# A change to a kernel

A Trainium2 kernel in raw Bass. Each change is traced through the code before it is run; then its result is given, and at the end why.

## The inputs

From the reference program:

~~~python
D_MODEL = 1024
BATCH = 1
SEQ = 256
DEPTH = 2
SSM_GROUPS = 32
SSM_GROUP_CH = 16
SSM_WIDTH = SSM_GROUPS * SSM_GROUP_CH
SSM_STATE = 64
DT_MIN = 0.001
DT_MAX = 0.1
N_HEADS = 8
HEAD_DIM = 64
ATTN_WIDTH = N_HEADS * HEAD_DIM
MOBA_BLOCK = 256
MOBA_TOPK = 3
Q_BLOCK = 128
ROPE_THETA = 10000.0
D_IN = SSM_WIDTH + 3 * ATTN_WIDTH + 2 * D_MODEL
N_GROUPS = 4
EXPERTS_PER_GROUP = 8
N_EXPERTS = N_GROUPS * EXPERTS_PER_GROUP
EXPERT_TOPK = 2
D_EXPERT = 512
EXPERT_ROWS = 256
NORM_EPS = 1e-6
kernel_name = "hybrid_s5_moba_hmoe_trunk"
~~~

The reference program's inputs, by name, type and shape:

~~~text
x: float32 [1, 256, 1024]
norm1_g: float32 [2, 1024]
w_in: float32 [2, 1024, 4096]
ssm_a_re: float32 [2, 32, 64]
ssm_a_im: float32 [2, 32, 64]
ssm_log_dt: float32 [2, 32]
ssm_b_re: float32 [2, 32, 64, 16]
ssm_b_im: float32 [2, 32, 64, 16]
ssm_c_re: float32 [2, 32, 16, 64]
ssm_c_im: float32 [2, 32, 16, 64]
ssm_d: float32 [2, 512]
w_glu: float32 [2, 512, 2048]
q_norm_g: float32 [2, 64]
k_norm_g: float32 [2, 64]
w_attn: float32 [2, 512, 1024]
w_out: float32 [2, 1024, 1024]
norm2_g: float32 [2, 1024]
router_w_group: float32 [2, 1024, 4]
router_b_group: float32 [2, 4]
router_w_expert: float32 [2, 1024, 32]
router_b_expert: float32 [2, 32]
w_gate_up: float32 [2, 32, 1024, 1024]
w_down: float32 [2, 32, 512, 1024]
~~~

## The kernel

This version passes the check below. Parts that the changes do not touch are left out, as marked.

~~~python
import math
from contextlib import ExitStack
import numpy as np
import concourse.bass as bass
from concourse import mybir
F32 = mybir.dt.float32
I32 = mybir.dt.int32
U32 = mybir.dt.uint32
ALU = mybir.AluOpType
ACT = mybir.ActivationFunctionType
AX = mybir.AxisListType
P = 128
DEPTH = 2
D = 1024
SEQ = 256
NT = SEQ // P
# ... lines 17 to 19 left out
TILES = GROUPS * NSTATE // P
QUADS = TILES // 4
HALF = SEQ // 2
TW = HALF + 1
# ... lines 24 to 35 left out
EXTRA = SEQ // SLOTS
# ... lines 37 to 60 left out
def constants():
    c = np.zeros((P, N_CONST), np.float32)
    def put(name, value):
        a, b = CONST[name]
        c[:, a:b] = value
# ... lines 66 to 72 left out
    ang = np.arange(SEQ, dtype=np.float32)[:, None] * inv[None, :]
# ... lines 74 to 92 left out
class Counted:
    def __init__(self, start, per):
        self.start, self.per, self.n = start, per, 0
    def add(self):
        self.n += 1
    def value(self):
        return self.start + self.n
    def next(self):
        self.add()
        return self.value()
    def close(self):
        assert self.n == self.per, (self.n, self.per)
def trunk(nc, x, norm1_g, w_in, ssm_a_re, ssm_a_im, ssm_log_dt, ssm_b_re, ssm_b_im, ssm_c_re, ssm_c_im,
# ... lines 106 to 111 left out
    def signal(name, times=1, start=0):
        sem = ctx.enter_context(nc.semaphore(name))
        per[sem.name], ahead[sem.name] = times, start
        return sem
    def at(sem, rnd, k):
        return rnd * per[sem.name] + k + ahead[sem.name]
    def counted(sem, rnd):
        return Counted(at(sem, rnd, 0), per[sem.name])
    ps = ctx.enter_context(nc.psum_tensor("ps", [P, 8, 512], F32))[:]
    xs = sb("xs", NT * D).rearrange("p (t d) -> p t d", t=NT)
    hT_all = sb("hT", KC * SEQ)
# ... lines 123 to 190 left out
    pre = a_(2048).rearrange("p (v i t) -> p v i t", v=4, i=4)
# ... lines 192 to 201 left out
    rms_inv = vtok_cols[:, 0:SEQ]
# ... lines 203 to 216 left out
    junk = mix
    oT = hT[:, 0:4]
    a_ = region(9 * SLOT)
    b_lhs_cols = a_(2048)
    c_lhs_cols = a_(1536)
    cosT = a_(TILES * TW).rearrange("p (i t) -> p i t", i=TILES)
    sinT = a_(TILES * TW).rearrange("p (i t) -> p i t", i=TILES)
    edge = a_(32).rearrange("p (q r i) -> p q r i", q=QUADS, r=2)
    b_lhs = b_lhs_cols.rearrange("p (r o q s) -> p r o q s", r=2, o=2, q=QUADS)
    c_lhs = c_lhs_cols.rearrange("p (v q s) -> p v q s", v=3, q=QUADS)
    b_raw = b_lhs_cols[:, 0:512].rearrange("p (r i h) -> p r i h", r=2, i=TILES)
    c_raw = b_lhs_cols[:, 512:1024].rearrange("p (r q s) -> p r q s", r=2, q=QUADS)
    a_ = region(10 * SLOT + 3 * D)
    xT = xs.rearrange("p t (h c s) -> p t h c s", h=2, c=4)[:, :, 0]
    ybuf = xs.rearrange("p t (h n) -> p t h n", h=2)[:, :, 1]
    back = route_cols.rearrange("p (t s) -> p t s", t=NT)
    match = a_(256)
    pick = match
    backT = a_(256).rearrange("p (t s) -> p t s", t=NT)
    act_buf = rope_cols
    ffT = a_(512).rearrange("p (c s) -> p c s", c=4)
    x_rows = hT_all.rearrange("p (t k q) -> p t k q", t=NT, k=KC)
    x_cols = xs.rearrange("p t (q k) -> p t k q", k=KC)
    act_rows = ffT
    a_ = region(7 * SLOT)
    ov_sel = a_(OV_BLOCKS * NJ).rearrange("p (b j) -> p b j", b=OV_BLOCKS)
    ov_tmp = a_(OV_BLOCKS * NJ).rearrange("p (b j) -> p b j", b=OV_BLOCKS)
    ov_on, ov_cum, ov_v = a_(NJ), a_(NJ), a_(NJ)
    ov_at = a_(OV_BLOCKS)
    const_in, x_in = signal("const_in", 16), signal("x_in", 32)
    layer_in = signal("layer_in", 5 * 16)
    rows_in, setup_in, dt_in = signal("rows_in", 5 * 16), signal("setup_in", 6 * 16), signal("dt_in", 16)
    first_u = [signal(f"first_u{i}", 16) for i in range(2)]
    front_loads = [3, 3, 3, 2, 0, 0, 0, 0, 0, 1, 1]
    unit_loads = [UNITS // 2 + 3, UNITS + 2, UNITS + 1, UNITS, UNITS, UNITS - 1, UNITS - 1, UNITS - 1, UNITS - 2, UNITS // 2, 2]
    landed = [signal(f"landed{i}", 16 * (front_loads[i] + unit_loads[i])) for i in range(RING + 2)]
    tail_in = [signal(f"tail_in{n}", TRIO * 16) for n in range(7)]
    freed = signal("freed", 3)
    ov_landed = signal("ov_landed", 16 * 6 * OV_PAIRS)
    front_used = signal("front_used", FRONT_USES)
    unit_used = signal("unit_used", UNIT_STEPS, UNIT_STEPS)
    ov_used = signal("ov_used", 3 * OV_PAIRS, 1)
    stored = signal("stored", 64)
    act_order, std_ready, rstd_ready = signal("act_order"), signal("std_ready"), signal("rstd_ready", 2)
    x_turned, x_act, x_dve, router_ready = signal("x_turned", 4), signal("x_act", 3), signal("x_dve", 2), signal("router_ready")
    mid_std, mid_rstd = signal("mid_std", 2), signal("mid_rstd", 2)
    diag_ready, hT_mm, spread_mm, spread, hT_ready = signal("diag_ready", 2), signal("hT_mm", 4), signal("spread_mm"), signal("spread"), signal("hT_ready", 8)
    u_mm, uT_ready, k_mm = (signal(n) for n in ("u_mm", "uT_ready", "k_mm"))
    q_raw, k_raw, v_raw = (signal(n, 2) for n in ("q_raw", "k_raw", "v_raw"))
    rope_ready, qk_sq, qk_ss, qk_std = signal("rope_ready"), signal("qk_sq", 4), signal("qk_ss", 2), signal("qk_std", 2)
    qk_inv = signal("qk_inv", 2)
    q_roped, k_roped = signal("q_roped", 2), signal("k_roped", 2)
    qk_turned, qT_ready, kT_ready = signal("qk_turned", 2), signal("qT_ready", 2), signal("kT_ready", 2)
    scored, maxed, exped = signal("scored", 3), signal("maxed", 3), signal("exped", 16)
    p_turned, pT_ready, pv_done, o_ready = signal("p_turned", 3), signal("pT_ready", 6), signal("pv_done", 3), signal("o_ready", 3)
    o_turned, oT_ready = signal("o_turned"), signal("oT_ready", 2)
    bu_done, scanned, rotated, carried = signal("bu_done", 8), signal("scanned", 8), signal("rotated", 32), signal("carried", 4)
    saved, y_square = signal("saved", 4), signal("y_square", 16)
    y_done, y_ready, gelu_in, gelu_tanh, z_ready = (signal(n, 16 if n == "gelu_tanh" else 8) for n in ("y_done", "y_ready", "gelu_in", "gelu_tanh", "z_ready"))
    gate_mm, gate_out = signal("gate_mm", 6), signal("gate_out", 8)
    glu_mm, glu_tanh, glu_out = signal("glu_mm", 3), signal("glu_tanh", 4), signal("glu_out", 4)
    ya_mm, mixed = signal("ya_mm", 3), signal("mixed", 4)
    mixT_mm, mixT_act, mixT_dve = signal("mixT_mm", 4), signal("mixT_act", 2), signal("mixT_dve", 2)
    wo_done, x_mid, x_sum, x_new = signal("wo_done", 3), signal("x_mid", 4), signal("x_sum", 4), [signal(f"x_new{t}", 2) for t in range(NT)]
    vec_mm, vec_ready = signal("vec_mm"), signal("vec_ready")
    turn_ready, one_ready, turns_ready, tables_ready = signal("turn_ready"), signal("one_ready", 2), signal("turns_ready", 2), signal("tables_ready")
    sin_ready, half_ready = signal("sin_ready", 2), signal("half_ready", 2)
    f_ready, expanded = signal("f_ready"), signal("expanded", 4)
    bt_mm, ct_mm, b_ready, c_ready = signal("bt_mm"), signal("ct_mm"), signal("b_ready", 4), signal("c_ready", 3)
    logits_mm, group_max, group_exp, top_diff, top_exp = (signal(n, k) for n, k in (
        ("logits_mm", NT), ("group_max", 1), ("group_exp", 2), ("top_diff", 1), ("top_exp", 1)))
    assigned = signal("assigned", NT)
    pos_mm, routed, ov_listed = (signal(n) for n in ("pos_mm", "routed", "ov_listed"))
    spared = signal("spared", 2)
    x_rows_ready = signal("x_rows_ready", 2)
    dve_layer, dve_list = signal("dve_layer", 194), signal("dve_list", 25)
    settled = signal("settled")
    pool_layer = signal("pool_layer", 31)
    def pair_signals(prefix, pairs, gathers):
        s = {}
        s["match"] = signal(prefix + "match", gathers)
        for n in ("gathered", "xT"):
            s[n] = signal(prefix + n, 2 * gathers)
        for n in ("back", "tanh", "silu", "h", "ffT_mm", "backT_mm", "ffT", "backT", "y0_mm", "y0", "y1"):
            s[n] = signal(prefix + n, pairs)
        return s
    main, over = pair_signals("m_", UNITS, UNITS), pair_signals("ov_", OV_PAIRS, OV_PAIRS + 2)
    Y_BANK = (2, 2, 2, 2, 2, 2, 2, 7)
    GATE_BANK = (0, 1, 0, 1, 0, 3, 3, 3)
    GLU_BANK = (4, 6, 4, 6)
    WO_BANK = (4, 6)
    LOGIT_BANK = (4, 0)
    def wide(ap, axis, shape):
        return ap.unsqueeze(axis).to_broadcast([P] + list(shape))
    win_d = w_in.rearrange("l (k p) n -> l p k n", p=P)
    wattn_d = w_attn.rearrange("l (k p) n -> l p k n", p=P)
    wglu_d = w_glu.rearrange("l (k p) n -> l p k n", p=P)
    wout_d = w_out.rearrange("l (k p) n -> l p k n", p=P)
    wgu_d = w_gate_up.rearrange("l e (p k) n -> (l e) p k n", p=P)
    wdn_d = w_down.rearrange("l e (p k) n -> (l e) p k n", p=P)
    U0, V0, GS, GA = 0, D, 2 * D, 3 * D
    def flat(ap):
        return ap.rearrange("o p c n -> (o p) c n")
    def expert_part(index, i):
        if i >= 2 * TRIO:
            return flat(wdn_d[bass.ds(index, 1)])
        return flat(wgu_d[bass.ds(index, 1), :, 4 * (i // TRIO):4 * (i // TRIO) + 4, :])
    block = ctx.enter_context(nc.Block())
    @block.sync
    def _(sp):
        sp.dma_start(const("ident"), consts[:, 0:P]).then_inc(x_in, 16)
        sp.dma_start(xs, x.rearrange("o (t p) d -> p (o t) d", p=P)).then_inc(x_in, 16)
        for l in range(DEPTH):
            one_layer = bass.ds(l, 1)
            def load_rows(i, w, k, c):
                sp.dma_start(wide_slot(i), flat(w[one_layer, :, k:k + 4, c:c + D])).then_inc(landed[i], 16)
            def load_glu(i, k):
                sp.dma_start(slot_cols(i).rearrange("p (k n) -> p k n", k=2),
                             flat(wglu_d[one_layer, :, k:k + 2, :])).then_inc(landed[i], 16)
            def load_layer(dst, src):
                sp.dma_start(dst, src).then_inc(layer_in, 16)
            def load_expert(i, index):
                sp.dma_start(wide_slot(i), expert_part(index, i)).then_inc(landed[i], 16)
            def load_setup(dst, src):
                sp.dma_start(dst, src).then_inc(setup_in, 16)
            if l:
                sp.wait_ge(unit_used, at(unit_used, l, -2))
            if l:
                load_rows(0, win_d, 0, U0)
                load_rows(1, win_d, 4, U0)
            else:
                for i in range(2):
# ... lines 349 to 405 left out
            for n, (part, a, b) in enumerate(((0, 0, 1), (0, 1, 2), (0, 2, 4), (1, 0, 2), (1, 2, 4))):
                if n in (0, 1, 3):
                    sp.wait_ge(freed, at(freed, l, (1, 2, 0, 3)[n]))
                else:
                    sp.wait_ge(unit_used, at(unit_used, l, part + 1))
# ... lines 411 to 413 left out
                for e, index in ((1, duo + 1 if part else second + 1), (0, duo if part else second), (2, second + 2)):
                    load_piece(TRIO * part + e, index, a, 3 if n == 2 and e == 1 else b, landed[TRIO * part + e])
# ... lines 416 to 422 left out
            for part in (1, 2):
                sp.wait_ge(unit_used, at(unit_used, l, 4 + part))
                sp.sem_inc(settled, 1)
                for e in range(2):
                    load_expert(TRIO * part + e, second + e)
            def load_unit(u, home):
                first = l * EXPERTS + (u - 1) * TRIO
                sp.dma_start(wide_slot(home), expert_part(first, 0)).then_inc(landed[home], 16)
                for part in range(3):
                    sp.wait_ge(unit_used, at(unit_used, l, u * 3 + (part - 2)))
                    sp.sem_inc(settled, 1)
                    for e in range(TRIO):
                        if part or e:
                            load_expert(TRIO * part + e, first + e)
# ... lines 437 to 444 left out
            most = sp.value_load(ov_flag[0:1, 0:1], min_val=0, max_val=SEQ)
            with sp.If(most > 0):
# ... lines 447 to 451 left out
                with sp.Fori(0, OV_PAIRS) as i:
                    sp.wait_ge(ov_used, at(ov_used, l, i * 3))
                    for e in range(2):
                        expert = sp.value_load(ov_ids[0:1, bass.ds(i * 2 + e, 1)], min_val=0, max_val=EXPERTS - 1)
                        for part in range(3):
                            slot = TRIO * part + e
# ... lines 458 to 467 left out
            for part in (1, 2):
                sp.wait_ge(unit_used, at(unit_used, l, 3 * (UNITS - 2) + part + 1))
                sp.sem_inc(settled, 1)
                for n, (a, b) in enumerate(((0, 2), (2, 3), (3, 4))):
                    if part == 2 and n == 2:
                        break
                    for e in range(TRIO):
                        load_piece(TRIO * part + e, last + e, a, b, tail_in[3 * part - 3 + n])
            for half in range(2):
                c = slice(512 * half, 512 * half + 512)
# ... lines 478 to 480 left out
        for half in range(2):
            c = slice(512 * half, 512 * half + 512)
# ... lines 483 to 487 left out
    def _(pe):
        def norm(n):
            for k in range(KC):
# ... lines 491 to 495 left out
                for t in range(NT):
                    mm = pe.transpose(ps[:, k // 2, (k % 2) * SEQ + t * P:(k % 2) * SEQ + (t + 1) * P],
# ... lines 498 to 518 left out
                for q in range(QUADS):
                    mm = pe.transpose(ps[:, 2 + r, q * P:(q + 1) * P],
                                      c_exp[:, r, q].rearrange("p g s -> p (g s)"), const("ident"))
            mm.then_inc(ct_mm, 1)
        pe.sem_inc(unit_used, ahead[unit_used.name])
        pe.sem_inc(ov_used, ahead[ov_used.name])
        pe.wait_ge(x_in, 32)
        norm(0)
        setup_vectors(0)
        for l in range(DEPTH):
            def weights(i, turn):
                pe.wait_ge(landed[i], at(landed[i], l, 16 * (turn + 1)))
            def project_u():
                for k in range(KC):
                    pe.wait_ge(hT_ready, at(hT_ready, l, k + 1))
                    if k % 4 == 0 and l:
                        weights(k // 4, 0)
                    elif k % 4 == 0:
                        pe.wait_ge(first_u[k // 4], 16)
                    for c in range(4):
                        mm = pe.matmul(ps[:, 4 + c // 2, (c % 2) * SEQ:(c % 2 + 1) * SEQ],
                                       wide_slot(k // 4)[:, k % 4, c * P:(c + 1) * P], hT[:, k],
                                       start=(k == 0 and c % 2 == 0), stop=(k == KC - 1), skip_group_check=True)
                mm.then_inc(u_mm, 1)
            def spread_rms():
                pe.wait_ge(diag_ready, at(diag_ready, l, 2))
                for t in range(NT):
                    mm = pe.matmul(ps[:, 6, t * P:(t + 1) * P], const("ones"), diag[:, t], start=True, stop=True)
                mm.then_inc(spread_mm, 1)
            def project_qk(which):
                if which == "q":
                    pe.wait_ge(hT_ready, at(hT_ready, l, KC))
                bank, slot, col = {"q": (0, 0, 512), "k": (2, 2, 0)}[which]
                for k in range(KC):
                    if k % 4 == 0:
                        weights(slot + k // 4, 0)
                    for t in range(NT):
                        mm = pe.matmul(ps[:, bank + t], hT[:, k, t * P:(t + 1) * P],
                                       wide_slot(slot + k // 4)[:, k % 4, col:col + 512], start=(k == 0), stop=(k == KC - 1))
                mm.then_inc(k_mm if which == "k" else front_used, 1)
            def project_v(t):
                if t == 0:
                    pe.wait_ge(uT_ready, at(uT_ready, l, 1))
                    pe.wait_ge(vec_ready, at(vec_ready, l, 1))
                for k in range(KC):
                    mm = pe.matmul(ps[:, 6 + t], hT[:, k, t * P:(t + 1) * P], wide_slot(2 + k // 4)[:, k % 4, 512:D],
                                   start=(k == 0), stop=(k == KC - 1))
                if t == NT - 1:
                    mm.then_inc(front_used, 1)
            def scan_input(k):
                half, q = divmod(k, 4)
                if k == 0:
# ... lines 571 to 584 stand in the diff
            def scan_output(k):
                q = k % 4
                if k == 0:
                    pe.wait_ge(c_ready, at(c_ready, l, 3))
                if 1 <= k < 7:
                    pe.wait_ge(y_ready, at(y_ready, l, k))
                pe.wait_ge(rotated, at(rotated, l, 4 * (k + 1)))
                for v in range(4):
                    for j in range(4):
                        mm = pe.matmul(ps[32 * j:32 * j + 32, Y_BANK[k], 0:P],
                                       c_lhs[:, (0, 1, 2, 2)[v], q, 32 * j:32 * j + 32], post[:, v, j],
                                       start=(v == 0), stop=(v == 3), skip_group_check=True)
                mm.then_inc(y_done, 1)
            def turn_heads(w):
                if w == 0:
                    pe.wait_ge(q_roped, at(q_roped, l, 2))
                    pe.wait_ge(gate_out, at(gate_out, l, 5))
                else:
                    pe.wait_ge(k_roped, at(k_roped, l, 2))
                    pe.wait_ge(qT_ready, at(qT_ready, l, 2))
                for t in range(NT):
                    for c in range(4):
                        mm = pe.transpose(ps[:, c // 2, (c % 2) * SEQ + t * P:(c % 2) * SEQ + (t + 1) * P],
                                          raw[:, 2 * w + t, c * P:(c + 1) * P], const("ident"))
                mm.then_inc(qk_turned, 1)
            BATCH = [(0, range(0, 8)), (1, range(0, 4)), (1, range(4, 8))]
            def bank(b):
                return (0, 2, 0)[b]
            def scores(b):
                tile, heads = BATCH[b]
                n = P * (tile + 1)
                if b == 0:
                    pe.wait_ge(gate_out, at(gate_out, l, 5))
                    pe.wait_ge(qT_ready, at(qT_ready, l, 2))
                    pe.wait_ge(kT_ready, at(kT_ready, l, 2))
                if b == 1:
                    pe.wait_ge(y_ready, at(y_ready, l, 7))
                    pe.wait_ge(gate_out, at(gate_out, l, 8))
                if b == 2:
                    pe.wait_ge(o_ready, at(o_ready, l, 1))
                for i, h in enumerate(heads):
                    r = slice(64 * (h % 2), 64 * (h % 2) + 64)
                    mm = pe.matmul(ps[:, bank(b) + h % 2, (i // 2) * n:(i // 2 + 1) * n],
                                   qT[r, h // 2, tile * P:(tile + 1) * P], kT[r, h // 2, 0:n], start=True, stop=True)
                mm.then_inc(scored, 1)
            def turn_probs(b):
                pe.wait_ge(exped, at(exped, l, (8, 12, 16)[b]))
                for j in range(8):
                    mm = pe.transpose(ps[:, bank(b) + j // 4, (j % 4) * P:(j % 4 + 1) * P], probs[:, j * P:(j + 1) * P],
                                      const("ident"))
                mm.then_inc(p_turned, 1)
            def values(b):
                tile, heads = BATCH[b]
                pe.wait_ge(pT_ready, at(pT_ready, l, 2 * (b + 1)))
                for i, h in enumerate(heads):
                    s = (h % 2) * (len(heads) // 2) + i // 2
                    for c in range(tile + 1):
                        j = s * (tile + 1) + c
                        mm = pe.matmul(ps[:, bank(b), i * HD:(i + 1) * HD], probs[:, j * P:(j + 1) * P],
                                       vtok[:, c, h * HD:(h + 1) * HD], start=(c == 0), stop=(c == tile))
                mm.then_inc(pv_done, 1)
            def turn_attention():
                pe.wait_ge(o_ready, at(o_ready, l, 3))
                for t in range(NT):
                    for c in range(4):
                        mm = pe.transpose(ps[:, 2 + c // 2, (c % 2) * SEQ + t * P:(c % 2) * SEQ + (t + 1) * P],
                                          attn[:, t, c * P:(c + 1) * P], const("ident"))
                mm.then_inc(o_turned, 1)
            def gate(j, ks=range(KC)):
                of_attention, u = divmod(j, 4)
                t, half = divmod(u, 2)
                slot = 2 * of_attention
                if u == 0:
                    weights(slot, 1)
                    weights(slot + 1, 1)
                if 0 in ks:
                    if j < 2:
                        pe.wait_ge(b_ready, at(b_ready, l, 4))
                    elif j < 5:
                        pe.wait_ge(gate_out, at(gate_out, l, j - 1))
                    elif j == 5:
                        pe.wait_ge(c_ready, at(c_ready, l, 3))
                    else:
                        pe.wait_ge(gate_out, at(gate_out, l, j))
                for k in ks:
                    mm = pe.matmul(ps[:, GATE_BANK[j]], hT[:, k, t * P:(t + 1) * P],
                                   wide_slot(slot + k // 4)[:, k % 4, 512 * half:512 * half + 512],
                                   start=(k == 0), stop=(k == KC - 1))
                if KC - 1 in ks:
                    mm.then_inc(front_used if u == 3 else gate_mm, 1)
            def attention_project(u):
                t, half = divmod(u, 2)
                if u == 0:
                    pe.wait_ge(oT_ready, at(oT_ready, l, 2))
                    weights(2, 2)
                if u >= 2:
                    pe.wait_ge(mixed, at(mixed, l, u - 1))
                for c in range(4):
                    mm = pe.matmul(ps[:, u % 2], oT[:, c, t * P:(t + 1) * P],
                                   wide_slot(2)[:, c, 512 * half:512 * half + 512], start=(c == 0), stop=(c == 3))
                mm.then_inc(front_used if u == 3 else ya_mm, 1)
            def ssm_project(u, ks=range(4)):
                t, half = divmod(u, 2)
# ... lines 688 to 694 stand in the diff
                        pe.wait_ge(y_ready, at(y_ready, l, 8))
                    else:
                        pe.wait_ge(glu_out, at(glu_out, l, u - 1))
                for k in ks:
                    for w in range(2):
                        mm = pe.matmul(ps[:, GLU_BANK[u] + w], uT[:, k, t * P:(t + 1) * P],
                                       slot_cols(k // 2).rearrange("p (k c n) -> p k c n", k=2, c=2)[:, k % 2, w, 512 * half:512 * half + 512],
                                       start=(k == 0), stop=(k == 3))
                if 3 in ks:
                    mm.then_inc(front_used if u == 3 else glu_mm, 1)
            def turn_mix(t):
                pe.wait_ge(mixed, at(mixed, l, 2 * (t + 1)))
                if t:
                    pe.wait_ge(mixT_act, at(mixT_act, l, t))
                    pe.wait_ge(mixT_dve, at(mixT_dve, l, t))
                for c in range(KC):
                    mm = pe.transpose(ps[:, 2 + c // 4, (c % 4) * P:(c % 4 + 1) * P], mix[:, t, c * P:(c + 1) * P],
                                      const("ident"))
                    if c % 4 == 3:
                        mm.then_inc(mixT_mm, 1)
            def project_out(t, half, ks=range(KC)):
                if half == 0 and 0 in ks:
                    pe.wait_ge(mixT_act, at(mixT_act, l, t + 1))
                    pe.wait_ge(mixT_dve, at(mixT_dve, l, t + 1))
                    pe.wait_ge(glu_out, at(glu_out, l, 3 + t))
                for k in ks:
                    if t == 0 and half == 0 and k % 4 == 0:
                        weights(9 + k // 4, 0)
                    mm = pe.matmul(ps[:, WO_BANK[t] + half], hT[:, k, t * P:(t + 1) * P],
                                   wide_slot(9 + k // 4)[:, k % 4, 512 * half:512 * half + 512], start=(k == 0), stop=(k == KC - 1))
                if KC - 1 in ks:
                    mm.then_inc(front_used if t and half else wo_done, 1)
            def turn_x(t, half):
                pe.wait_ge(x_mid, at(x_mid, l, 2 * t + half + 1))
                for c in range(4 * half, 4 * half + 4):
                    bank = 1 if t and c >= 6 else 2 * t + half
                    mm = pe.transpose(ps[:, bank, (c % 4) * P:(c % 4 + 1) * P], xs[:, t, c * P:(c + 1) * P], const("ident"))
                mm.then_inc(x_turned, 1)
            def route(t, half):
                if t == 0 and half == 0:
                    pe.wait_ge(router_ready, at(router_ready, l, 1))
                if (t, half) != (0, 1):
                    pe.wait_ge(x_act, at(x_act, l, 2 * t + half - t + 1))
                if half:
                    pe.wait_ge(x_dve, at(x_dve, l, t + 1))
                for k in range(4 * half, 4 * half + 4):
                    mm = pe.matmul(ps[:, LOGIT_BANK[t], 0:36], hT[:, k, t * P:(t + 1) * P], router_w[:, k],
                                   start=(k == 0), stop=(k == KC - 1))
                if half:
                    mm.then_inc(logits_mm, 1)
            def positions(t):
                pe.wait_ge(assigned, at(assigned, l, t + 1))
                pe.matmul(ps[:, 1, 32 * t:32 * t + 32], const("upto"), assign[:, t], start=(t == 0), stop=False, skip_group_check=True)
# ... lines 748 to 847 left out
            def unit(i, experts, lane_cols, first=False, last=False, turn=0, odd=False):
                def arrived(part):
                    for e in range(experts):
                        slot = TRIO * part + e
# ... lines 852 to 857 left out
                        else:
                            pieces = 0 if first else (2, 1, 0)[part] - (e == 2)
# ... lines 860 to 862 left out
                for h in range(2):
# ... lines 864 to 868 left out
                    for k in range(4 * h, 4 * h + 4):
# ... lines 870 to 873 left out
                        for half in range(2):
                            for n in range(4):
                                r = slice(LANE * n, LANE * (n + 1))
# ... lines 877 to 886 left out
                def down(c, half):
                    for n in range(4):
                        r = slice(LANE * n, LANE * (n + 1))
# ... lines 890 to 910 left out
            def pair(S, i):
                pe.wait_ge(S["xT"], at(S["xT"], l, 2 * i + 2))
                for k in range(KC):
                    for half in range(2):
                        for e in range(2):
                            rows_e = slice(SLOTS * e, SLOTS * (e + 1))
# ... lines 917 to 924 left out
                for half in range(2):
                    for c in range(4):
                        for e in range(2):
                            rows_e = slice(SLOTS * e, SLOTS * (e + 1))
# ... lines 929 to 959 left out
            most = pe.value_load(ov_flag[0:1, 0:1], min_val=0, max_val=SEQ)
# ... lines 961 to 977 left out
    def _(act):
# ... lines 979 to 988 left out
        def norm_squares(n):
# ... lines 990 to 992 left out
            act.wait_ge(act_order, A.value())
# ... lines 994 to 999 left out
        def setup_sines(n, h):
# ... lines 1001 to 1004 left out
            act.activation(sinT[:, 8 * h:8 * h + 8], turn_a[:, h], ACT.Sin, scale=TWO_PI).then_inc(sin_ready, 1)
# ... lines 1006 to 1009 left out
        for l in range(DEPTH):
# ... lines 1011 to 1030 left out
            def save(k):
                act.wait_ge(scanned, at(scanned, l, k + 1))
                act.copy(edge[:, k], wst[:, :, :, HALF - 1]).then_inc(saved, 1)
# ... lines 1034 to 1124 left out
            def x_square(t, half):
                c = slice(512 * half, 512 * half + 512)
# ... lines 1127 to 1171 left out
            most = act.value_load(ov_flag[0:1, 0:1], min_val=0, max_val=SEQ)
# ... lines 1173 to 1188 left out
    def _(ve):
# ... lines 1190 to 1196 left out
        def norm_turned(n, gain):
            for k in range(KC):
                if k % 2 == 0:
                    ve.wait_ge(hT_mm, at(hT_mm, n, k // 2 + 1))
                ve.tensor_scalar(hT[:, k], ps[:, k // 2, (k % 2) * SEQ:(k % 2 + 1) * SEQ], gain[:, k:k + 1], None,
                                 ALU.mult).then_inc(hT_ready, 1)
        def angles(S, h):
            a, b = turn_a[:, h], turn_b[:, h]
            tiles = slice(8 * h, 8 * h + 8)
            step = wide(const("step"), 1, [8, TW])
            ve.tensor_tensor(a, step, wide(turns_hi[:, tiles], 2, [8, TW]), ALU.mult).then_inc(dve_layer, 1)
# ... lines 1208 to 1212 left out
            ve.tensor_tensor(b, step, wide(turns_lo[:, tiles], 2, [8, TW]), ALU.mult).then_inc(dve_layer, 1)
# ... lines 1214 to 1219 left out
        def exp(S, out, x, n):
# ... lines 1221 to 1227 left out
            for part in (LN2_HIGH, LN2_LOW):
                ve.scalar_tensor_tensor(r, k, -part, r, ALU.mult, ALU.add).then_inc(dve_layer, 1)
# ... lines 1230 to 1289 left out
            ve.tensor_tensor(sc1, a_bar_im, a_im, ALU.mult).then_inc(dve_layer, 1)
            ve.wait_ge(dve_layer, S.next())
            ve.tensor_tensor(f_re, f_re, sc1, ALU.add).then_inc(dve_layer, 1)
            ve.wait_ge(dve_layer, S.next())
            ve.tensor_tensor(f_re, f_re, den, ALU.mult).then_inc(dve_layer, 1)
            ve.wait_ge(dve_layer, S.next())
            ve.tensor_tensor(f_im, a_bar_im, a_re, ALU.mult).then_inc(dve_layer, 1)
            ve.wait_ge(dve_layer, S.next())
            ve.tensor_tensor(sc1, sc0, a_im, ALU.mult).then_inc(dve_layer, 1)
            ve.wait_ge(dve_layer, S.next())
            ve.tensor_tensor(f_im, f_im, sc1, ALU.subtract).then_inc(dve_layer, 1)
            ve.wait_ge(dve_layer, S.next())
            ve.tensor_tensor(f_im, f_im, den, ALU.mult).then_inc(f_ready, 1)
        def setup_second(n, S):
            for h in range(2):
                ve.wait_ge(half_ready, at(half_ready, n, h + 1))
                b = turn_b[:, h]
                ins = ve.tensor_scalar(cosT[:, 8 * h:8 * h + 8], b, -2.0, 1.0, ALU.mult, ALU.add)
                if h == 0:
                    ins.then_inc(dve_layer, 1)
                    ve.wait_ge(dve_layer, S.next())
                else:
                    ins.then_inc(tables_ready, 1)
                    ve.wait_ge(sin_ready, at(sin_ready, n, 2))
                    ve.wait_ge(tables_ready, at(tables_ready, n, 1))
        take_vectors(0)
        norm_turned(0, turned("norm1"))
        ve.wait_ge(const_in, 16)
        norm_scale(0)
        for l in range(DEPTH):
            L = counted(dve_layer, l)
            for ap, value in ((glog[:, :, 0:8 - EGROUPS], -BIG), (ov_slot, -1.0), (ov_weight, 0.0), (chosen[:, TRIO * (UNITS - 1):], 1.0)):
                ve.memset(ap, value).then_inc(dve_layer, 1)
                ve.wait_ge(dve_layer, L.next())
            setup_first(l, L)
            ve.wait_ge(spread_mm, at(spread_mm, l, 1))
            ve.tensor_copy(rms_inv, ps[:, 6, 0:SEQ]).then_inc(spread, 1)
            ve.wait_ge(spread, at(spread, l, 1))
            ve.wait_ge(u_mm, at(u_mm, l, 1))
            ve.tensor_tensor(uT, ps[:, 4:6].rearrange("p b (q s) -> p (b q) s", q=2), wide(rms_inv, 1, [QUADS, SEQ]),
                             ALU.mult).then_inc(uT_ready, 1)
            angles(L, 0)
            angles(L, 1)
            setup_second(l, L)
            def head_rms(w):
                ve.wait_ge(qk_sq, at(qk_sq, l, 2 * w + 2))
                ve.tensor_reduce(head_ss[:, 2 * w:2 * w + 2], squares.rearrange("p t (h d) -> p t h d", h=HEADS), AX.X,
                                 ALU.add).then_inc(qk_ss, 1)
                ve.wait_ge(qk_std, at(qk_std, l, w + 1))
                ve.reciprocal(head_ss[:, 2 * w:2 * w + 2], head_rs[:, 2 * w:2 * w + 2]).then_inc(qk_inv, 1)
            head_rms(0)
            head_rms(1)
# ... lines 1342 to 1356 stand in the diff
                ve.wait_ge(dve_layer, L.next() - 1)
                ve.tensor_tensor(pre[:, 2], pre[:, 2], pre[:, 3], ALU.subtract).then_inc(dve_layer, 1)
                ve.wait_ge(dve_layer, L.next())
                if k > 0:
                    ve.wait_ge(rotated, at(rotated, l, 4 * k))
                if 0 < k <= 4:
                    ve.wait_ge(saved, at(saved, l, k))
                if half:
                    ve.wait_ge(carried, at(carried, l, q + 1))
                for j in range(4):
                    for r in range(2):
                        first = 0.0 if half == 0 else carry[:, r, 4 * q + j:4 * q + j + 1]
                        ins = ve.tensor_tensor_scan(wst[:, r, j], decay[:, 4 * q + j:4 * q + j + 1].to_broadcast([P, HALF]),
                                                    pre[:, 2 * r, j], first, ALU.mult, ALU.add)
                ins.then_inc(scanned, 1)
            def skip(k):
                half, q = divmod(k, 4)
                ve.wait_ge(y_done, at(y_done, l, k + 1))
                if k > 0:
                    ve.wait_ge(z_ready, at(z_ready, l, k))
                ve.scalar_tensor_tensor(y1, uT[:, q, half * HALF:(half + 1) * HALF], turned("skip")[:, q:q + 1],
                                        ps[:, Y_BANK[k], 0:P], ALU.mult, ALU.add).then_inc(y_ready, 1)
            def softmax_in(b):
                ve.wait_ge(scored, at(scored, l, b + 1))
                if b > 0:
                    ve.wait_ge(pv_done, at(pv_done, l, b))
                bank = (0, 2, 0)[b]
                flat_ps = ps[:, bank:bank + 2].rearrange("p b n -> p (b n)")
                if b == 0:
                    v, w = (z.rearrange("p (s k) -> p s k", s=8) for z in (probs, flat_ps))
                    ve.tensor_tensor(v, w, wide(const("causal"), 1, [8, P]), ALU.add).then_inc(dve_layer, 1)
                    ve.wait_ge(dve_layer, L.next())
                    ve.tensor_reduce(row_max, v, AX.X, ALU.max).then_inc(dve_layer, 1)
                    ve.wait_ge(dve_layer, L.next())
                    n = 8
                else:
                    v, w = (z.rearrange("p (s c k) -> p s c k", s=4, c=2) for z in (probs, flat_ps))
                    ve.tensor_copy(v[:, :, 0], w[:, :, 0]).then_inc(dve_layer, 1)
                    ve.wait_ge(dve_layer, L.next())
                    ve.tensor_tensor(v[:, :, 1], w[:, :, 1], wide(const("causal"), 1, [4, P]), ALU.add).then_inc(dve_layer, 1)
                    ve.wait_ge(dve_layer, L.next())
                    ve.tensor_reduce(row_max[:, 0:4], probs.rearrange("p (s k) -> p s k", s=4), AX.X, ALU.max).then_inc(dve_layer, 1)
                    ve.wait_ge(dve_layer, L.next())
                    n = 4
                ve.tensor_scalar(row_max[:, 0:n], row_max[:, 0:n], -ATT_SCALE, None, ALU.mult).then_inc(maxed, 1)
            def attention_out(b):
                ve.wait_ge(pv_done, at(pv_done, l, b + 1))
                n = (8, 4, 4)[b]
                ve.reciprocal(row_inv[:, 0:n], row_sum[:, 0:n]).then_inc(dve_layer, 1)
                ve.wait_ge(dve_layer, L.next())
                dst = attn[:, (0, 1, 1)[b], (0, 0, 256)[b]:(512, 256, 512)[b]].rearrange("p (h d) -> p h d", h=n)
                ve.tensor_tensor(dst, ps[:, (0, 2, 0)[b], 0:n * HD].rearrange("p (h d) -> p h d", h=n),
                                 wide(row_inv[:, 0:n], 2, [n, HD]), ALU.mult).then_inc(o_ready, 1)
            def rope_k(t):
                if t == 0:
                    ve.wait_ge(k_raw, at(k_raw, l, 2))
# ... lines 1413 to 1448 left out
            def residual(t, half):
# ... lines 1450 to 1453 left out
                c = slice(512 * half, 512 * half + 512)
# ... lines 1455 to 1560 left out
            trios = slice(0, TRIO * (UNITS - 1))
            duo = slice(TRIO * (UNITS - 1), EXPERTS)
# ... lines 1563 to 1570 left out
            ve.wait_ge(dve_layer, L.value())
# ... lines 1572 to 1663 left out
            most = ve.value_load(ov_flag[0:1, 0:1], min_val=0, max_val=SEQ)
            with ve.If(most > 0):
                Q = counted(dve_list, l)
                def by_round(z):
                    return z.rearrange("p (r e) -> p r e", r=EXTRA)
                ve.tensor_tensor(by_round(ov_on), wide(left, 1, [EXTRA, EXPERTS]), wide(const("ov_limit"), 2, [EXTRA, EXPERTS]), ALU.is_gt).then_inc(dve_list, 1)
                ve.wait_ge(dve_list, Q.next())
                ve.tensor_tensor_scan(ov_cum, const("ones")[:, 0:NJ], ov_on, 0.0, ALU.mult, ALU.add).then_inc(dve_list, 1)
                ve.wait_ge(dve_list, Q.next())
                ve.tensor_tensor(ov_sel, wide(ov_cum, 1, [OV_BLOCKS, NJ]), wide(const("ov_block"), 2, [OV_BLOCKS, NJ]), ALU.is_equal).then_inc(dve_list, 1)
                ve.wait_ge(dve_list, Q.next())
                ve.tensor_tensor(ov_sel, ov_sel, wide(ov_on, 1, [OV_BLOCKS, NJ]), ALU.mult).then_inc(dve_list, 1)
                ve.wait_ge(dve_list, Q.next())
                ve.tensor_tensor(ov_tmp.rearrange("p b (r e) -> p (b r) e", e=EXPERTS), ov_sel.rearrange("p b (r e) -> p (b r) e", e=EXPERTS),
                                 wide(const("expert"), 1, [OV_BLOCKS * EXTRA, EXPERTS]), ALU.mult).then_inc(dve_list, 1)
                ve.wait_ge(dve_list, Q.next())
                ve.tensor_reduce(ov_at, ov_tmp, AX.X, ALU.add).then_inc(dve_list, 1)
                ve.wait_ge(dve_list, Q.next())
                ve.tensor_copy(ov_ids, ov_at).then_inc(ov_listed, 1)
                served, beyond = trio_tmp[:, 0:EXPERTS], trio_tmp[:, EXPERTS:2 * EXPERTS]
                ve.tensor_scalar(served, chosen, float(LANE), float(LANE), ALU.mult, ALU.add).then_inc(dve_list, 1)
                ve.wait_ge(dve_list, Q.next())
                for t in range(NT):
                    ve.tensor_tensor(beyond, slot_of[:, t], served, ALU.subtract).then_inc(dve_list, 1)
                    ve.wait_ge(dve_list, Q.next())
                    ve.tensor_tensor(by_round(ov_v), wide(beyond, 1, [EXTRA, EXPERTS]), wide(const("ov_limit"), 2, [EXTRA, EXPERTS]),
                                     ALU.subtract).then_inc(dve_list, 1)
                    ve.wait_ge(dve_list, Q.next())
                    ve.tensor_tensor(ov_tmp, ov_sel, wide(ov_v, 1, [OV_BLOCKS, NJ]), ALU.mult).then_inc(dve_list, 1)
                    ve.wait_ge(dve_list, Q.next())
                    ve.tensor_reduce(ov_slot[:, t, 0:OV_BLOCKS], ov_tmp, AX.X, ALU.add).then_inc(dve_list, 1)
                    ve.wait_ge(dve_list, Q.next())
                    for r in range(EXTRA):
                        e = slice(r * EXPERTS, (r + 1) * EXPERTS)
                        ve.tensor_tensor(ov_tmp[:, :, e], ov_sel[:, :, e], wide(weight_of[:, t], 1, [OV_BLOCKS, EXPERTS]), ALU.mult).then_inc(dve_list, 1)
                        ve.wait_ge(dve_list, Q.next())
                    ve.tensor_reduce(ov_weight[:, t, 0:OV_BLOCKS], ov_tmp, AX.X, ALU.add).then_inc(dve_list, 1)
                    ve.wait_ge(dve_list, Q.next())
# ... lines 1702 to 1718 left out
            with ve.Else():
                for s in [dve_list, ov_listed] + [over[n] for n in ("match", "xT", "back", "silu", "h", "backT", "y1")]:
# ... lines 1721 to 1737 left out
    def _(pool):
# ... lines 1739 to 1761 left out
        for l in range(DEPTH):
# ... lines 1763 to 1779 left out
            def rotate(k):
                half, q = divmod(k, 4)
                tiles = slice(4 * q, 4 * q + 4)
                pool.wait_ge(scanned, at(scanned, l, k + 1))
                if k > 0:
                    pool.wait_ge(y_done, at(y_done, l, k))
                for v, (table, r) in enumerate(((cosT, 0), (sinT, 1), (sinT, 0), (cosT, 1))):
                    pool.tensor_tensor(post[:, v], wst[:, r], table[:, tiles, 0:HALF], ALU.mult).then_inc(rotated, 1)
                if half == 0:
                    cs, sn = (wide(table[:, tiles, HALF], 1, [2, 4]) for table in (cosT, sinT))
                    c = carry[:, :, tiles]
                    pool.wait_ge(saved, at(saved, l, k + 1))
                    pool.tensor_tensor(c[:, 0:2], edge[:, q], cs, ALU.mult).then_inc(pool_layer, 1)
                    pool.tensor_tensor(c[:, 2:4], edge[:, q], sn, ALU.mult).then_inc(pool_layer, 1)
# ... lines 1794 to 1798 left out
            def gelu(k):
# ... lines 1800 to 1803 left out
                pool.tensor_tensor(uT[:, q, half * HALF:(half + 1) * HALF], y2, y1, ALU.mult).then_inc(z_ready, 1)
# ... lines 1805 to 1836 left out
def kernel(**inputs):
# ... lines 1838 to 1850 left out
    args.append(nc.dram_tensor("out_dram", (1, SEQ, D), _mybir.dt.float32, kind="ExternalOutput").ap())
# ... lines 1852 to 1854 left out
~~~

## The check

Each version is built for the chip and then run in the instruction-level simulator with its race detector on. The run must end, and the outputs must be finite and agree with the reference within bounds. A version can fail by a data race, a semaphore race, a deadlock, NaN or inf, wrong values, a read of memory that it has not written, or a refusal by the build. The simulator fills memory that was never written with NaN and refuses most reads of bytes that still belong to an earlier tile.

## Change 1, to the kernel above

~~~diff
--- before.py
+++ after.py
@@ -571,14 +571,14 @@
                     pe.wait_ge(uT_ready, at(uT_ready, l, 1))
                 if k == 0:
                     pe.wait_ge(b_ready, at(b_ready, l, 4))
-                if k == 1:
                     pe.wait_ge(v_raw, at(v_raw, l, 2))
                 if k >= 2:
                     pe.wait_ge(scanned, at(scanned, l, k - 1))
                 for part in range(2):
-                    for j in (0, 2, 1, 3):
-                        r = slice(64 * (j // 2), 64 * (j // 2) + 64)
-                        mm = pe.matmul(ps[:, 4 + 2 * (k % 2) + j // 2, (2 * part + j % 2) * P:(2 * part + j % 2 + 1) * P],
+                    for j in range(4):
+                        r = slice(32 * j, 32 * j + 32)
+                        c = SEQ * (k % 2) + P * part
+                        mm = pe.matmul(ps[:, 4 + j, c:c + P],
                                        b_lhs[r, part, j % 2, q], uT[r, q, half * HALF:(half + 1) * HALF],
                                        start=True, stop=True)
                 mm.then_inc(bu_done, 1)
@@ -688,7 +688,7 @@
                 if 0 in ks:
                     pe.wait_ge(z_ready, at(z_ready, l, 4 * (t + 1)))
                     if u == 0:
-                        pe.wait_ge(scanned, at(scanned, l, 7))
+                        pe.wait_ge(scanned, at(scanned, l, 8))
                         weights(0, 2)
                         weights(1, 2)
                     elif u == 1:
@@ -1342,15 +1342,13 @@
             def scan(k):
                 half, q = divmod(k, 4)
                 tiles = slice(4 * q, 4 * q + 4)
-                b = 4 + 2 * (k % 2)
                 ve.wait_ge(bu_done, at(bu_done, l, k + 1))
-                cs, sn = (x[:, tiles, 0:HALF].rearrange("p (b j) t -> p b j t", b=2) for x in (cosT, sinT))
-                re, im = (ps[:, b:b + 2, r * SEQ:(r + 1) * SEQ].rearrange("p b (j t) -> p b j t", j=2) for r in range(2))
-                out4 = [pre[:, v].rearrange("p (b j) t -> p b j t", b=2) for v in range(4)]
+                cs, sn = (x[:, tiles, 0:HALF] for x in (cosT, sinT))
+                re, im = (ps[:, 4:8, SEQ * (k % 2) + P * r:SEQ * (k % 2) + P * r + P] for r in range(2))
                 if k > 0:
                     ve.wait_ge(scanned, at(scanned, l, k))
                 for o, x, table in ((0, re, cs), (1, im, sn), (2, im, cs), (3, re, sn)):
-                    ve.tensor_tensor(out4[o], x, table, ALU.mult).then_inc(dve_layer, 1)
+                    ve.tensor_tensor(pre[:, o], x, table, ALU.mult).then_inc(dve_layer, 1)
                     L.add()
                 ve.wait_ge(dve_layer, L.value() - 2)
                 ve.tensor_tensor(pre[:, 0], pre[:, 0], pre[:, 1], ALU.add).then_inc(dve_layer, 1)
~~~

### Trace

1. The diff, hunk by hunk.
- Hunk 1, `scan_input` on TensorE: the `v_raw` wait moves from `k == 1` into `k == 0`. `j` runs 0 to 3 in order. The row slice `r` shrinks from 64 to 32 partitions. The output moves from banks `4 + 2*(k%2) + j//2` to bank `4 + j`, columns `SEQ*(k%2) + P*part`. The operand `b_lhs[r, part, j % 2, q]` keeps its index.
- Hunk 2, `ssm_project`: the `scanned` wait at `u == 0` goes from 7 to 8.
- Hunk 3, `scan` on VectorE: `re` and `im` become views of `ps[:, 4:8, ...]`; `cs`, `sn` and `pre[:, o]` lose the `(b j)` split. No wait changes.

2. Shapes and legality of the matmul. `b_lhs` is `p r o q s` with 2048 = 2·2·4·128, so `b_lhs[r, part, j%2, q]` is [32, 128]. `uT[r, q, ...]` is [32, 128] with HALF = 128. The output is [128, 128] fp32, columns 0, 128, 256 or 384 onward, inside one bank. Both operands start at partition 0, 32, 64 or 96. The Trainium skill, TensorE: Matmul & The Clock Gate, gives exactly these four starts as row tile positions and requires the position to match the operands' start. The operands are legal.

3. Is the arithmetic kept? Old code: j = 0 and j = 1 both contract rows 0-63, with `o` = 0 and `o` = 1, into state tiles 4q and 4q+1. Each state tile holds 128 / 64 = 2 groups, which is 2·16 = 32 channels. Chunk q holds 128 channels, so tile j takes channels 32j to 32j+31. For the 64-row form to be right, `o = 0` must carry its values in rows 0-31 and 64-95 with zeros in the other rows, and `o = 1` the reverse. The new slices: j = 0 rows 0-31 with o = 0, j = 1 rows 32-63 with o = 1, j = 2 rows 64-95 with o = 0, j = 3 rows 96-127 with o = 1. These match the nonzero blocks under that layout. The lines that fill `b_lhs` are left out. The rows read are a subset of those read before, so no unwritten SBUF is touched.

4. Does the reader match the writer? Old reader index: tile (b, j) = 2b + j. New: `re[:, j]` is bank 4+j, columns `SEQ*(k%2)` to +128; `im[:, j]` is the next 128 columns. The writer puts part 0 and part 1 there. Shapes are [128, 4, 128] for `re`, `cs` and `pre[:, o]`. One PSUM input per instruction, as before. Every column read is written in the same trip, and with `start=True, stop=True` nothing accumulates, so cleared written-bits leave the other half's data intact. The values line up.

5. Row tiles within a trip. Within one part, the four row tiles write four different banks. Bank 4+j is only ever written by row tile j in `scan_input`. No two row tiles share a bank inside this function.

6. Bank use per trip, old against new.
- Old: k = 0 banks 4, 5; k = 1 banks 6, 7; k = 2 banks 4, 5; k = 7 banks 6, 7. Neighbouring trips use disjoint banks.
- New: k = 0 banks 4-7 columns 0-255; k = 1 banks 4-7 columns 256-511; k = 2 columns 0-255; k = 7 columns 256-511. Neighbouring trips share all four banks, on all 128 partitions.

7. What orders TensorE's writes of trip k+1 after VectorE's reads of trip k? VectorE does `ve.wait_ge(bu_done, at(bu_done, l, k + 1))`, then four `tensor_tensor` reads of banks 4-7, and much later `ins.then_inc(scanned, 1)`.
- k = 1 on TensorE: `if k == 0` is false, the `if k == 1` block is removed, `if k >= 2` is false. `scan_input(1)` has no wait at all. Meanwhile `scan(0)` is released by `bu_done` = 1 and reads banks 4-7, columns 0-255.
- k = 2: `pe.wait_ge(scanned, at(scanned, l, k - 1))` waits for `scanned` = 1, the end of `scan(0)`. VectorE's `scan(1)` waits for `bu_done` = 2 and `scanned` = 1, and then reads banks 4-7. The same increment releases both: TensorE writes columns 0-255 while VectorE reads columns 256-511 of the same banks.
- k = 4: waits for `scanned` = 3, the same value that releases `scan(3)`.
- k = 7: waits for `scanned` = 6, which also releases `scan(6)`.
The addresses are disjoint, the banks and quadrants are not. The Trainium skill, PSUM — Partial Sum Buffer, states that two engines on one bank and quadrant collide whether or not the columns differ, and that PSUM must be guarded by bank, not by address.

8. Could another wait close this? The order in which TensorE calls these functions is left out. Among printed waits, `rotated` ≥ 4(k+1) in `scan_output(k)` implies `scanned` ≥ k+1, and `y_ready` implies the same through `y_done`. To close step 7 by `rotated`, `scan_output(k)` would have to stand before `scan_input(k+1)` on every trip. The printed `k - 1` wait would then be redundant, and the `k % 2` double buffering pointless; both show `scan_input(k+1)` is meant to overlap `scan(k)`. The printed lines give no order between them, so the conflict stands.

9. The moved `v_raw` wait. Trip 0 now writes banks 6 and 7, which `project_v` fills as `ps[:, 6 + t]`. `pe.wait_ge(v_raw, at(v_raw, l, 2))` at k = 0 holds the write until both evacuations signal. Banks 4 and 5 are covered by the `uT_ready` wait, as is the `rms_inv` copy from bank 6, which VectorE completes through `spread` before `uT_ready`. Deadlock would come if `project_v(1)` were issued after `scan_input(0)`; that call order is left out, and the printed lines show no cycle.

10. The `scanned` wait of 8. `ssm_project(0)` writes `GLU_BANK[0] + w` = banks 4 and 5. The last reader of those was `scan(6)` and is now `scan(7)`, so 8 is the needed value. `signal("scanned", 8)` reaches it each layer. `scan(7)` needs `bu_done` = 8, `rotated` = 28 and `carried`; `rotated` = 28 needs `y_done` = 6, and the old wait for 7 already depended on `y_done` = 5 through `rotated` = 24. `scan_output(5)` or `scan_input(7)` after this point in the left-out order would hang.

11. `Y_BANK[7]` = 7. `scan_output(7)` waits for `rotated` = 32, which follows `scanned` = 8, so all scan reads of bank 7 are finished. `scan_output(0..6)` use bank 2, and the gates use banks 0, 1 and 3, outside the changed range.

12. Counts. `bu_done` still gets one increment per trip, 8 per layer; `scan` still adds four `dve_layer` increments with `L.add()`, so 194 is unchanged.

13. Weighing. Values, shapes and counts hold. The possible hangs of steps 9 and 10 rest on unseen lines. The fault shown by printed lines is the shared banks 4-7: a TensorE write of trip k+1 unordered against VectorE's reads of trip k, first between `scan_input(1)` and `scan(0)` in layer 0, and again at each later trip. The forecast is a PSUM bank conflict reported as a data race.

Verdict before the run: it fails with a data race (chance of passing: 12 in 100).

### Result

The version failed with a data race.

~~~text
PsumBankConflict: PSUM bank conflict (core 0): DVE READ(ps) and the earlier PE WRITE(ps) both use PSUM bank 4, partitions 0-31, and nothing orders them: the earlier instruction is PE instruction #132 and engine DVE is only synchronized with PE instructions through #123.
Prior Instruction I-995 :  PE Matmult out=[dt.float32@ps_set+2304:[[4096, 128], [1, 128]]] in=[dt.float32@pool_all_set+28928:[[45056, 32], [1, 128]], dt.float32@pool_all_set+36992:[[45056, 32], [1, 128]]] start_tensor_calc=True stop_tensor_calc=True tile_size=(32, 128) tile_position=(0, 0) 
Current Instruction I-6200 : DVE TensorTensor wait:S[bu_done]>=1 out=[dt.float32@pool_all_set+16384:[[45056, 128], [1, 512]]] in=[dt.float32@ps_set+2048:[[4096, 128], [512, 4], [1, 128]], dt.float32@pool_all_set+40448:[[45056, 128], [129, 4], [1, 128]]] op=AluOpType.mult  update:S[dve_layer]++1
~~~

## Trying a fix

Step 7 found this. The write at `ps_set+2304` is bank 4, column 256: `scan_input(1)`, tile (0, 0). I-6200, at `ps_set+2048`, is the first read of `scan(0)`. With four banks filled per trip, every trip after the first must wait for `scanned` of the trip before.

~~~diff
--- before.py
+++ after.py
@@ -573,6 +573,6 @@
                     pe.wait_ge(b_ready, at(b_ready, l, 4))
                     pe.wait_ge(v_raw, at(v_raw, l, 2))
-                if k >= 2:
-                    pe.wait_ge(scanned, at(scanned, l, k - 1))
+                if k >= 1:
+                    pe.wait_ge(scanned, at(scanned, l, k))
                 for part in range(2):
                     for j in range(4):
~~~

`scanned` = k follows all four PSUM reads of `scan(k - 1)`, because its add and subtract wait for them, so trips no longer meet in banks 4-7. The new risk is deadlock: `scan(k - 1)` needs `rotated` = 4(k - 1), hence `scan_output(k - 3)` before `scan_input(k)`. A `skip` standing earlier on VectorE could ask for more. That call order is left out, but the usual interleaving would satisfy it. No count changes. Chance of passing: 77 in 100.

The patched version passed the check.

The run confirms the build, the order in banks 4-7 and the absence of deadlock; the patched version was not run on a chip. The patch cures the fault but over-orders. "must wait for `scanned`" is false: the four multiplies of `scan(k - 1)` are its only PSUM reads, and a signal on the last would do. Given up is any overlap of `scan_input(k)` with `scan(k - 1)`. The forecast guessed at the call order.

## Why change 1 failed

The deciding rule comes from the Trainium skill, PSUM — Partial Sum Buffer: two engines on one bank and quadrant collide even at disjoint columns. Before the change, `4 + 2 * (k % 2) + j // 2` gave neighbouring trips disjoint banks, so the `scanned` wait of `k - 1` sufficed. On a chip the overlap raises a collision error and the reads can return wrong data.

The trace in hindsight. The forecast was right, and step 7 decided it. Step 8 rested on the left-out call order and inferred the overlap from the `k - 1` wait; the message confirms it for trips 0 and 1. The later-trip conflicts of step 7 were not run, since the check stopped first; the patched version orders them through `scanned` >= k. Step 3 rested on the left-out fill of `b_lhs`, and steps 9 and 10 on call order. The patched version keeps the 32-row slices, the moved `v_raw` wait and the `scanned` wait of 8, and its pass settles those doubts in the simulator.

To carry over. When a change turns PSUM double buffering by bank into double buffering by columns of the same banks and quadrants, check for each trip that TensorE's next write waits on the last read of the trip before in those banks and quadrants. A wait that lags one trip was enough only while the banks were disjoint.
